# A change to a kernel

A Trainium2 kernel in raw Bass. Each change is traced through the code before it is run; then its result is given, and at the end why.

## The inputs

From the reference program:

~~~python
D_MODEL = 1024
BATCH = 1
SEQ = 1024
DEPTH = 1
DEC_BATCH = 8
DEC_SEQ = 8
PAST_LEN = 4096
PAGE_SIZE = 128
HEAD_DIM = 64
MIX_W = D_MODEL
H_A = 8
H_B = 4
H_C = 4
A_W = H_A * HEAD_DIM
B_W = H_B * HEAD_DIM
C_W = H_C * HEAD_DIM
DECAY_LORA = 32
AAA_LORA = 32
GATE_LORA = 96
A_SPLIT = (A_W, A_W, A_W, DECAY_LORA, AAA_LORA, GATE_LORA)
A_COLS = sum(A_SPLIT)
B_SPLIT = (B_W, B_W, B_W)
B_COLS = sum(B_SPLIT)
IDX_HEADS = 8
IDX_DIM = 64
C_SPLIT = (C_W, C_W, C_W, IDX_HEADS * IDX_DIM, IDX_DIM, IDX_HEADS)
C_COLS = sum(C_SPLIT)
W_IN = A_COLS + B_COLS + C_COLS
DIL_GROUPS = ((128, 1), (512, 4), (2048, 16))
WINDOW = max(w for w, _ in DIL_GROUPS)
TOPK_MAX = 256
Q_BLOCK = 128
N_BUCKETS = 32
REL_MAX_DIST = 4096
N_ATT_HEADS = H_B + H_C
D_FF = -(-(8 * D_MODEL) // (3 * 256)) * 256
PLE_DIM = 256
RMS_EPS = 1e-6
LN_EPS = 1e-5
GN_EPS = 64e-5
STATE_NAMES = ('a_wkv', 'a_shift', 'b_k', 'b_v', 'c_k', 'c_v', 'c_idx')
kernel_name = 'hymba_rwkv7_dilated_dsa_step'
~~~

The reference program's inputs, by name, type and shape:

~~~text
x_prompt: float32 [1, 1024, 1024]
x_sample: float32 [8, 8, 1024]
state_a_wkv: float32 [8, 1, 8, 64, 64]
state_a_shift: float32 [8, 1, 1696]
cache_b_k: float32 [8, 1, 2048, 4, 64]
cache_b_v: float32 [8, 1, 2048, 4, 64]
cache_c_k: float32 [320, 1, 128, 4, 64]
cache_c_v: float32 [320, 1, 128, 4, 64]
cache_c_idx: float32 [320, 1, 128, 64]
page_table: int32 [8, 32]
p_prompt: float32 [1, 1, 1024, 256]
p_sample: float32 [1, 8, 8, 256]
g_mix: float32 [1, 1024]
w_in: float32 [1, 1024, 3816]
mu_a: float32 [1, 1696]
w0_a: float32 [1, 512]
w2_a: float32 [1, 32, 512]
a0_a: float32 [1, 512]
a2_a: float32 [1, 32, 512]
g2_a: float32 [1, 96, 512]
kk_a: float32 [1, 512]
ka_a: float32 [1, 512]
rk_a: float32 [1, 8, 64]
lnx_g: float32 [1, 512]
lnx_b: float32 [1, 512]
idx_ln_g: float32 [1, 64]
idx_ln_b: float32 [1, 64]
rel_bias: float32 [32, 8]
w_out: float32 [1, 1024, 1024]
g_ffn: float32 [1, 1024]
w_gate: float32 [1, 1024, 2816]
w_up: float32 [1, 1024, 2816]
w_down: float32 [1, 2816, 1024]
g_ple: float32 [1, 1024]
w_ple_gate: float32 [1, 1024, 1024]
w_ple_proj: float32 [1, 256, 1024]
g_final: float32 [1024]
~~~

## The kernel

This version passes the check below. Parts that the changes do not touch are left out, as marked.

~~~python
from contextlib import ExitStack
import numpy as np
import concourse.bass as bass
from concourse import mybir
F32 = mybir.dt.float32
BF16 = mybir.dt.bfloat16
I32 = mybir.dt.int32
ALU = mybir.AluOpType
ACT = mybir.ActivationFunctionType
AX = mybir.AxisListType
P = 128
D_MODEL = 1024
SEQ = 1024
N_SEQ, DEC = 8, 8
# ... lines 15 to 17 left out
A_W, B_W, C_W = 512, 256, 256
# ... lines 19 to 22 left out
COL_QX = COL_C + 3 * C_W
# ... lines 24 to 28 left out
PAST = 4096
# ... lines 30 to 32 left out
KSEL = 256
NEG = -1e30
TAKEN = -3e38
PCH = 8
CHW = W_IN // PCH
def phase_input(nc, D):
    QT = SEQ // P
# ... lines 40 to 44 left out
        sb = lambda n, s, dt=F32: ctx.enter_context(nc.sbuf_tensor("i_" + n, s, dt))
        ps = lambda n, s: ctx.enter_context(nc.psum_tensor("i_" + n, s, F32))
        sem = lambda n: nc.alloc_semaphore("i_" + n)
# ... lines 48 to 52 left out
        ident = sb("ident", [P, P])
# ... lines 54 to 57 left out
        half = sb("half", [P, 1])
# ... lines 59 to 73 left out
        unsel = sb("unsel", [P, SEQ], BF16)
# ... lines 75 to 78 left out
        consts = sem("consts")
# ... lines 80 to 93 left out
        half_at = sem("half")
# ... lines 95 to 97 left out
        own_at = sem("own")
        unsel_at = sem("unsel")
        unsel_out = sem("unsel_out")
        score_out = sem("score_out")
        stored = [sem(f"stored{c}") for c in range(PCH)]
# ... lines 103 to 222 left out
                def own(ins):
                    own_n[0] += 1
                    ins.then_inc(own_at, 1)
                    dve.wait_ge(own_at, own_n[0])
# ... lines 227 to 260 left out
                def select(i, rounds):
                    L = P * (i + 1)
                    for r in rounds:
                        src = work if r else score
                        own(nc.vector.max(top8[:, :], src[:, 0:L]))
                        own(nc.vector.match_replace(work[:, 0:L], top8[:, :], src[:, 0:L], TAKEN))
# ... lines 267 to 344 left out
def phase_mlp(nc, D):
# ... lines 346 to 348 left out
    DC, DW = 4, D_MODEL // 4
    LAST = TILES - 1
    rows_of = lambda t: P if t < LAST else LIVE - LAST * P
    with ExitStack() as ctx:
        sb = lambda n, s, dt=F32: ctx.enter_context(nc.sbuf_tensor("m_" + n, s, dt))
        sem = lambda n: nc.alloc_semaphore("m_" + n)
# ... lines 355 to 364 left out
        ident = sb("ident", [P, P])
        gffn = sb("gffn", [P, KO])
        gple = sb("gple", [P, KO])
        half = sb("half", [P, 1])
# ... lines 369 to 421 left out
        units = [(0, t) for t in range(LAST)] + [(0, LAST)] + [(1, t) for t in range(LAST)] \
# ... lines 423 to 425 left out
        DBANKS = 5
# ... lines 427 to 557 left out
                def finish(t):
                    r = rows_of(t)
                    for b in range(2):
                        act.wait_ge(done, 2 * t + b + 1)
                        if t:
                            act.wait_ge(gated, 2 * t)
                        src = B[0:r, b, :] if t < LAST or b == 0 else B[64:P, b, :]
                        nc.scalar.activation(gate[0:r, 512 * b:512 * b + 512], src, ACT.Sigmoid).then_inc(sig_at, 1)
                    if t == LAST:
                        act.wait_ge(pp_done, 2 * t + 2)
                        nc.scalar.activation(ppx[0:64, :], B[64:P, 3, :], ACT.Copy).then_inc(ppx_at, 1)
                    act.wait_ge(summed, 2 * t + 2)
                    if t:
                        act.wait_ge(ms2_at, t)
                    act.wait_ge(squared, N1 + min(t + 2, N4))
                    nc.scalar.activation(junk[0:r, :], hres[0:r, t, :], ACT.Square, accum_out=ss2[0:r, :])\
                        .then_inc(squared2, 1)
# ... lines 575 to 867 left out
H_A = 8
# ... lines 869 to 877 left out
        self.eng, self.sem, self.n = eng, sem, 0
# ... lines 879 to 884 left out
        sb = lambda n, s, dt=F32: ctx.enter_context(nc.sbuf_tensor("a_" + n, s, dt))
# ... lines 886 to 888 left out
        self.last, self.unsel = sb("last", [P, SEQ]), sb("unsel", [P, SEQ], BF16)
# ... lines 890 to 893 left out
        self.S = {n: nc.alloc_semaphore("a_" + n) for n in names}
        self.nc, self.D = nc, D
    def load_first(self, sp):
        D, S = self.D, self.S
# ... lines 898 to 904 left out
        for dst, name in ((self.w2x, "w2x"), (self.a2x, "a2x"), (self.g2, "g2_a")):
# ... lines 906 to 908 left out
        nc, S = self.nc, self.S
# ... lines 910 to 924 left out
    chunks = lambda j: 1 if j == 0 else 2
# ... lines 926 to 931 left out
        sb = lambda n, s: ctx.enter_context(nc.sbuf_tensor("a_" + n, s, F32))
        ps = lambda n, s: ctx.enter_context(nc.psum_tensor("a_" + n, s, F32))
        sem = lambda n: nc.alloc_semaphore("a_" + n)
# ... lines 935 to 940 left out
        ident, low0, low0T, own = at("ident"), at("low0"), at("low0T"), at("own")
# ... lines 942 to 945 left out
        half = sb("half", [P, H_A])
# ... lines 947 to 949 left out
        kk, kksq, k2, ka, pv, rv, bv, qv = (sb(n, [P, A_W]) for n in ("kk", "kksq", "k2", "ka", "pv", "rv", "bv", "qv"))
# ... lines 951 to 961 left out
        N = sb("N", [P, 2, 2, A_W])
# ... lines 963 to 975 left out
        S = {n: sem(n) for n in (
            "st_in n_in v_in d dmu m lora loraT lT z sig cum exps kk sq ssk "
            "rsk kkn k2 p r b q rk bonus pown own owned bq pr evacB evacP mat mats LT1 L xt0 low vb lnb Wdone W Udone U Sdone "
            "Ydone yev ST yc ysq var rstd out stored cached stT stTe Zdone zev VUx Sxdone Sfin soT souT sout souted wkv "
            "const").split()}
# ... lines 981 to 1027 left out
                def store(j):
                    R, t0 = rows_of(j), row_at(j)
                    sp.wait_ge(S["out"], j + 1)
                    sp.dma_start(D["ymix"][t0:t0 + R, 0:A_W], out[0:R, :]).then_inc(S["stored"], 16)
# ... lines 1032 to 1470 left out
                def select(n):
                    for _, k in zip(range(n), rounds):
                        mix_.round_of(dve, k)
# ... lines 1474 to 1822 left out
def phase_mix(nc, D):
# ... lines 1824 to 1827 left out
FAR = PAST + DEC - 1
TCH, TCW = 9, 471
NT = TCH * TCW
SPAN = SEQ + P - 1
S_TOT = PAST + DEC
# ... lines 1833 to 1847 stand in the diff
    def bit(self, own, b):
        v, lo, hi = self.nc.vector, slice(0, 64), slice(64, P)
        cut = self.cut[:, :].bitcast(F32)
# ... lines 1851 to 1861 stand in the diff
            own(v.tensor_scalar(self.over[:, :], self.score[:, :], cut, None, ALU.is_gt, ALU.add,
                                accum_out=self.count[:, :]))
            own(v.tensor_copy(self.upper[:, :], self.count[hi, :]))
            own(v.tensor_scalar(self.upper[:, :], self.count[lo, :], self.upper[:, 0:1], None, ALU.add))
            own(v.tensor_scalar(self.room[lo, :], self.upper[:, :], -1.0, float(KSEL), ALU.mult, ALU.add))
        elif k == 1:
            own(v.tensor_scalar(self.same[:, :], self.score[:, :], cut, None, ALU.is_equal))
        elif k == 2:
            own(v.tensor_tensor_scan(self.rank[:, :], self.same[:, :], self.same[:, :], 0.0, ALU.add, ALU.max))
            own(v.tensor_tensor(self.upper[:, :], self.room[lo, :], self.rank[lo, self.width - 1:self.width], ALU.subtract))
            own(v.tensor_copy(self.room[hi, :], self.upper[:, :]))
        elif k == 3:
            own(v.scalar_tensor_tensor(self.same[:, :], self.rank[:, :], self.room[:, 0:1], self.same[:, :], ALU.is_le,
# ... lines 1875 to 1941 stand in the diff
                    sp.dma_start(bias[:, h, :], src).then_inc(table_in[h], 16)
                sp.dma_start(ident[:, :], D["ident"]).then_inc(S["consts"], 16)
                def load(i):
                    for kind, col in ((0, COL_B), (1, COL_C)):
# ... lines 1946 to 1949 left out
                sp.dma_start(kth.score[0:64, 0:S_HALF], D["s_score"][:, 0:S_HALF]).then_inc(s_score_in, 16)
                sp.dma_start(kth.score[64:P, :], D["s_score"][:, S_HALF:S_TOT]).then_inc(s_score_in, 16)
# ... lines 1952 to 2016 stand in the diff
                def own(ins):
# ... lines 2018 to 2131 stand in the diff
                        pe.wait_ge(table_in[h], 16)
# ... lines 2133 to 2139 stand in the diff
                    turn_rows(0, g)
# ... lines 2141 to 2156 stand in the diff
    CH = 2 * NCH
    KEYS = J * P
    TOT = KEYS + DEC
    COL = COL_C if sparse else COL_B
    KS, VS = 8, 12
    TURN_BANKS = (0, 1, 3, 4)
    LOGIT_BANKS = (2, 7)
    with ExitStack() as ctx:
        sb = lambda n, s, dt=F32: ctx.enter_context(nc.sbuf_tensor(f"{tag}_" + n, s, dt))
        sem = lambda n: nc.alloc_semaphore(f"{tag}_" + n)
        ident = sb("ident", [P, P])
# ... lines 2168 to 2173 left out
        bias = sb("bias", [P, TOT])
        logit = sb("logit", [P, 2, TOT])
# ... lines 2176 to 2178 left out
        PT = sb("PT", [P, 2, 4, P])
        PTn = sb("PTn", [DEC, P])
        mx = sb("mx", [P, 2, NCH + 1])
        nmx = sb("nmx", [P, 2])
        den = sb("den", [P, 2])
        rden = sb("rden", [P, 2])
# ... lines 2185 to 2188 left out
        turned, turned_out = sem("turned"), sem("turned_out")
        if sparse:
            spread = sb("spread", [P, 2, P])
            spreadb = sb("spreadb", [P, 2, P], BF16)
            unsel = sb("unsel", [P, TOT], BF16)
            pages = sb("pages", [P, N_SEQ], I32)
            part = sb("part", [P, 1])
            idx4 = sb("idx4", [P, N_SEQ], I32)
# ... lines 2197 to 2202 stand in the diff
        keysT_out = [sem(f"keysT_out{i}") for i in range(2)]
        K_in = [sem(f"K_in{n}") for n in range(KS)]
        V_in = [sem(f"V_in{n}") for n in range(VS)]
        def source(name, g, c, n):
            return D[name][4 * g + n].rearrange("(p j) w -> p j w", j=J)[:, 4 * c:4 * c + 4, :]
        with nc.Block() as block:
# ... lines 2209 to 2214 left out
            def load_small(eng):
                eng.dma_start(ident[:, :], D["ident"]).then_inc(new_in, 16)
                eng.dma_start(new[:, :], D["proj"][SEQ:SEQ + 64, COL:COL + B_COLS]).then_inc(new_in, 16)
                if sparse:
                    eng.dma_start(spread[:, :, :], D["spread"]).then_inc(spread_in, 16)
                    for k in range(2):
                        eng.dma_start(unsel[64 * k:64 * k + 64, :], D["s_unsel"]).then_inc(unsel_in, 16)
# ... lines 2222 to 2242 left out
                def values(numbers):
                    for k in numbers:
                        if k >= VS:
                            eng.wait_ge(S["pv"], (k - VS) // 4 + 1)
                        piece_dma(eng, "c_v" if sparse else "b_v", k, Vp[:, k % VS, :], V_in[k % VS])
# ... lines 2248 to 2252 left out
            def _(sp):
# ... lines 2254 to 2261 left out
                c0 = A_W + (B_W if sparse else 0)
                sp.dma_start(D["ymix"][SEQ + 64:ROWS, c0:c0 + B_W], D["x"][SEQ + 64:ROWS, 0:B_W])\
                    .then_inc(pad_stored, 16)
                for g in range(2):
                    sp.wait_ge(S["out"], g + 1)
                    r0 = SEQ + 32 * g
                    sp.dma_start(D["ymix"][r0:r0 + 32, c0:c0 + B_W], out[:, :]).then_inc(S["stored"], 16)
                sp.wait_ge(S["stored"], 32)
                sp.wait_ge(pad_stored, 16)
            @block.gpsimd
            def _(pool):
                nc.gpsimd.memset(Qb[:, :, :, :], 0.0).then_inc(zeroed, 1)
# ... lines 2274 to 2279 stand in the diff
                    load_small(act)
                    load_bias(act)
                    load_late(act)
# ... lines 2283 to 2289 left out
                def softmax(g):
                    act.wait_ge(S["nmx"], g + 1)
                    nc.scalar.activation(logit[:, g, :], logit[:, g, :], ACT.Exp, bias=nmx[:, g:g + 1],
                                         accum_out=den[:, g:g + 1]).then_inc(S["prob"], 1)
# ... lines 2294 to 2299 left out
                for k in range(CH):
                    act.wait_ge(S["probT"], k + 1)
                    if k >= 2:
                        act.wait_ge(S["pv"], k - 1)
                    nc.scalar.activation(PT[:, k % 2, :, :],
                                         B[:, TURN_BANKS[k % 4], :].rearrange("p (j q) -> p j q", j=4),
                                         ACT.Copy).then_inc(S["PT"], 1)
            @block.vector
            def _(dve):
                own_n = [0]
                def own(ins):
# ... lines 2311 to 2316 stand in the diff
                    if ch >= 2:
                        dve.wait_ge(S["products"], ch - 1)
                    nc.vector.tensor_copy(KpT[:, ch % 2, n, i, :], B[:, TURN_BANKS[b % 4], :])\
                        .then_inc(keysT_out[i], 1)
                def logits(g, c):
                    last, s = c == NCH, g * (NCH + 1) + c
                    cols = slice(KEYS, TOT) if last else slice(512 * c, 512 * c + 512)
                    b = bias[:, cols] if last else \
                        bias[:, 0:KEYS].rearrange("q (p j) -> q j p", j=J)[:, 4 * c:4 * c + 4, :]
                    w = DEC if last else 512
                    src, dst = B[:, LOGIT_BANKS[s % 2], 0:w], logit[:, g, cols]
                    if not last:
                        src, dst = (x.rearrange("q (j p) -> q j p", j=4) for x in (src, dst))
                    if last:
                        dve.wait_ge(S["newT"], g + 1)
                    else:
                        dve.wait_ge(S["products"], g * NCH + c + 1)
                    nc.vector.tensor_tensor_reduce(out=dst, in0=src, in1=b, scale=1.0, scalar=-3e38, op0=ALU.add,
                                                   op1=ALU.max, accum_out=mx[:, g, c:c + 1]).then_inc(S["logit"], 1)
# ... lines 2336 to 2340 left out
                def finish(g):
                    dve.wait_ge(S["prob"], g + 1)
                    own(nc.vector.reciprocal(rden[:, g:g + 1], den[:, g:g + 1]))
                    dve.wait_ge(S["PTn"], g + 1)
                    nc.vector.tensor_copy(PTn[:, :], B[0:DEC, 5, 0:P]).then_inc(S["rden"], 1)
                    dve.wait_ge(S["out_new"], g + 1)
                    if g == 0:
                        dve.wait_ge(masks_in, 32)
                    nc.vector.scalar_tensor_tensor(on[:, :], B[:, 6, 0:B_W], rden[:, g:g + 1], hmask[:, :], ALU.mult,
                                                   ALU.mult).then_inc(S["on"], 1)
                    dve.wait_ge(S["picked"], g + 1)
                    if g:
                        dve.wait_ge(S["stored"], 16)
                    nc.vector.tensor_copy(out[:, :], B[0:32, 5, 0:B_W]).then_inc(S["out"], 1)
# ... lines 2355 to 2366 left out
                for pair in range(2):
                    for k in range(2):
                        rows = slice(64 * k, 64 * k + 64)
                        h = 2 * pair + k
                        nc.vector.tensor_scalar(
                            Qb[rows, pair, :, 8 * h:8 * h + 8],
                            B[rows, 5, 64 * pair:64 * pair + 64].rearrange("p (n t) -> p n t", n=N_SEQ), 0.125, None,
                            ALU.mult).then_inc(turned_out, 1)
                    nc.vector.tensor_copy(KnT[:, pair, :], B[:, 5, P + 64 * pair:P + 64 * pair + 64])\
                        .then_inc(turned_out, 1)
                for ch in range(CH):
# ... lines 2378 to 2380 left out
                    if ch == 0:
                        dve.wait_ge(S["bias_in"], 16 * 4 * DEC)
                    if ch:
                        logits((ch - 1) // NCH, (ch - 1) % NCH)
# ... lines 2385 to 2390 stand in the diff
                finish(0)
                finish(1)
            @block.tensor
            def _(pe):
                mm_ = lambda o, l, r, s=True, e=True: nc.tensor.matmul(o, l, r, start=s, stop=e)
                tp = nc.tensor.transpose
# ... lines 2397 to 2451 left out
                def turn_probs(k):
                    g, c = k // NCH, k % NCH
                    if k >= 4:
                        pe.wait_ge(S["PT"], k - 3)
                    if c == 0:
                        pe.wait_ge(S["prob"], g + 1)
                    for j in range(4):
                        mm = tp(B[:, TURN_BANKS[k % 4], P * j:P * j + P], logit[:, g, 512 * c + P * j:512 * c + P * j + P],
                                ident[:, :])
                    mm.then_inc(S["probT"], 1)
# ... lines 2462 to 2491 left out
def phase_index_c(nc, D, mix_):
    J = PAST // P
    NQ = 4
    STEPS = NQ * N_SEQ
    TOT = PAST + DEC
    with ExitStack() as ctx:
        sb = lambda n, s, dt=F32: ctx.enter_context(nc.sbuf_tensor("x_" + n, s, dt))
        sem = lambda n: nc.alloc_semaphore("x_" + n)
# ... lines 2500 to 2504 left out
        table_out, stored = mix_.S["table_out"], mix_.S["score_out"]
        ident = sb("ident", [P, P])
# ... lines 2507 to 2527 left out
        with nc.Block() as block:
# ... lines 2529 to 2611 left out
            def _(pe):
# ... lines 2613 to 2644 left out
                for s in range(STEPS):
# ... lines 2646 to 2650 left out
                    mm_(B[:, 2 + s % 2, :], qd[:, s % N_SEQ, :], kxT[:, s % 2, :]).then_inc(products, 1)
# ... lines 2652 to 2657 left out
                pe.wait_ge(relun_at, 1)
                for n in range(N_SEQ):
# ... lines 2660 to 2667 stand in the diff
           "last_score": (P, SEQ), "s_score": (64, S_TOT)}
# ... lines 2669 to 2676 stand in the diff
    block = i[:, None] // 64 == i[None, :] // 64
    low = (i[:, None] < i[None, :]) & block
# ... lines 2679 to 2710 left out
    sparse = np.where(dist >= 0, 0.0, NEG)
# ... lines 2712 to 2762 left out
def program(nc, D, phases=None):
# ... lines 2764 to 2771 left out
    D = {n: nc.dram_tensor(n, a.shape, mybir.dt.from_np(a.dtype), kind="ExternalInput").ap()
         for n, a in arrays.items()}
    for n, shape in SCRATCH.items():
        D[n] = nc.dram_tensor(n, shape, F32, kind="Internal").ap()
    for n, shape in SCRATCH_BF16.items():
        D[n] = nc.dram_tensor(n, shape, BF16, kind="Internal").ap()
    for n, shape in OUTPUTS.items():
        D[n] = nc.dram_tensor(n, shape, F32, kind="ExternalOutput").ap()
# ... lines 2780 to 2796 left out
~~~

## The check

Each version is built for the chip and then run in the instruction-level simulator with its race detector on. The run must end, and the outputs must be finite and agree with the reference within bounds. A version can fail by a data race, a semaphore race, a deadlock, NaN or inf, wrong values, a read of memory that it has not written, or a refusal by the build. The simulator fills memory that was never written with NaN and refuses most reads of bytes that still belong to an earlier tile.

## Change 1, to the kernel above

~~~diff
--- before.py
+++ after.py
@@ -1833,15 +1833,24 @@
 S_HALF = PAST // 2
 S_BITS = 32
 S_STEPS = S_BITS + 5
+S_EARLY = 22
 class Kth:
     def __init__(self, nc, sb, tag, width):
         self.nc, self.width = nc, width
         self.score, self.same = sb(tag + "score", [P, width]), sb(tag + "same", [P, width])
         self.rank = sb(tag + "rank", [P, width])
         self.over = sb(tag + "over", [P, width], BF16)
-        self.cut, self.step = sb(tag + "cut", [P, 1], I32), sb(tag + "step", [64, 1], I32)
+        self.cut, self.move = sb(tag + "cut", [P, 1], I32), sb(tag + "move", [64, 1], I32)
         self.count, self.upper = sb(tag + "count", [P, 1]), sb(tag + "upper", [64, 1])
         self.room = sb(tag + "room", [P, 1])
+        self.unsel, self.fresh = sb(tag + "unsel", [P, S_HALF], BF16), sb(tag + "fresh", [P, DEC], BF16)
+    def step(self, own, k):
+        if k == 0:
+            self.start(own)
+        if k < S_BITS:
+            self.bit(own, S_BITS - 1 - k)
+        else:
+            self.finish(own, k - S_BITS)
     def start(self, own):
         own(self.nc.vector.memset(self.cut[:, :], 0))
         own(self.nc.vector.memset(self.score[0:64, S_HALF:self.width], -3.4028234e38))
@@ -1851,11 +1860,11 @@
         own(v.tensor_scalar(self.over[:, :], self.score[:, :], cut, None, ALU.is_ge, ALU.add, accum_out=self.count[:, :]))
         own(v.tensor_copy(self.upper[:, :], self.count[hi, :]))
         own(v.tensor_scalar(self.upper[:, :], self.count[lo, :], self.upper[:, 0:1], KSEL - 0.5, ALU.add, ALU.is_lt))
-        own(v.tensor_scalar(self.step[:, :], self.upper[:, :], float(2 ** b) if b < 31 else -1.0, None, ALU.mult))
-        own(v.scalar_tensor_tensor(self.cut[lo, :], self.step[:, :], 2 ** (b - 1) if b else 0, self.cut[lo, :],
+        own(v.tensor_scalar(self.move[:, :], self.upper[:, :], float(2 ** b) if b < 31 else -1.0, None, ALU.mult))
+        own(v.scalar_tensor_tensor(self.cut[lo, :], self.move[:, :], 2 ** (b - 1) if b else 0, self.cut[lo, :],
                                    ALU.bitwise_xor, ALU.bitwise_xor))
         own(v.tensor_scalar(self.cut[hi, :], self.cut[lo, :], 0, None, ALU.bitwise_xor))
-    def finish(self, own, k, unsel, fresh):
+    def finish(self, own, k):
         v, lo, hi = self.nc.vector, slice(0, 64), slice(64, P)
         cut = self.cut[:, :].bitcast(F32)
         if k == 0:
@@ -1875,67 +1884,69 @@
                                        ALU.mult))
             own(v.tensor_tensor(self.same[:, :], self.same[:, :], self.over[:, :], ALU.add))
         else:
-            own(v.tensor_scalar(unsel, self.same[:, 0:S_HALF].rearrange("q (p j) -> q j p", j=PAST // P), 0.5, NEG,
+            own(v.tensor_scalar(self.unsel[:, :].rearrange("q (j p) -> q j p", p=64),
+                                self.same[:, 0:S_HALF].rearrange("q (p j) -> q j p", j=PAST // P), 0.5, NEG,
                                 ALU.is_lt, ALU.mult))
-            own(v.tensor_scalar(fresh, self.same[hi, S_HALF:self.width], 0.5, NEG, ALU.is_lt, ALU.mult))
-def phase_prompt(nc, D):
+            own(v.tensor_scalar(self.fresh[hi, :], self.same[hi, S_HALF:self.width], 0.5, NEG, ALU.is_lt, ALU.mult))
+def phase_prompt(nc, D, kth):
     QT = SEQ // P
     FIRST = KSEL // P
     LAST = QT - 1
-    units = [(i, kind, h) for i in range(QT) for kind in range(2) for h in range(4)]
-    N = len(units)
+    pairs = [(i, kind, r) for i in range(QT) for kind in range(2) for r in range(2)]
+    M = len(pairs)
+    NG = 4
+    ROWS_AT = ((0, 1), (2,), (3,), ())
     with ExitStack() as ctx:
         sb = lambda n, s, dt=F32: ctx.enter_context(nc.sbuf_tensor("p_" + n, s, dt))
         ps = lambda n, s: ctx.enter_context(nc.psum_tensor("p_" + n, s, F32))
         sem = lambda n: nc.alloc_semaphore("p_" + n)
         ident = sb("ident", [P, P])
         identb = sb("identb", [P, P], BF16)
+        flip = sb("flip", [P, P])
         bias = sb("bias", [P, 8, SPAN])
         rows = sb("rows", [P, 2, 2, 2 * B_W])
-        KT = sb("KT", [64, 8, SEQ])
+        KT = sb("KT", [P, 4, SEQ])
         V = sb("V", [P, QT, 2, B_W])
-        QTt = sb("QTt", [64, 2, 8, P])
-        logit = sb("logit", [P, 2, SEQ])
-        prob = sb("prob", [P, 2, SEQ])
-        PT = sb("PT", [P, 2, QT, P])
+        QTt = sb("QTt", [P, 2, 4, P])
+        prob = sb("prob", [P, 2, 2, SEQ])
+        PT = sb("PT", [P, 2, 2, QT, P])
         unsel = sb("unsel", [P, 2, SEQ], BF16)
-        kth = Kth(nc, sb, "s_", S_HALF + DEC)
-        s_unsel = sb("s_unsel", [P, S_HALF], BF16)
-        s_fresh = sb("s_fresh", [P, DEC], BF16)
-        mx = sb("mx", [P, 2])
-        nmx = sb("nmx", [P, 2])
-        den = sb("den", [P, 2, 4])
-        rden = sb("rden", [P, 2, 4])
+        mx = sb("mx", [P, 2, 2])
+        nmx = sb("nmx", [P, 2, 2])
+        den = sb("den", [P, 4, 4])
+        rden = sb("rden", [P, 4, 4])
+        outT = sb("outT", [P, 2, P])
         out = sb("out", [P, 2, B_W])
         psS = ps("psS", [P, 2, 1024])
         psP = ps("psP", [P, 2, 512])
-        psO = ps("psO", [P, 2, 512])
+        psO = ps("psO", [P, 2, P])
+        psR = ps("psR", [P, 2, P])
         S = {n: sem(n) for n in (
-            "consts identb turned_out logits logit nmx prob PT pv rden out own s_steps probT_bank").split()}
+            "consts identb rowsT rows_out logits logit nmx prob probT PT pv outT rden own").split()}
         rows_in = [sem(f"rows_in{u}") for u in range(2)]
         unsel_in = [sem(f"unsel_in{u}") for u in range(2)]
-        V_in = sem("V_in")
-        s_score_in, s_unsel_out = sem("s_score_in"), sem("s_unsel_out")
-        turns = sem("turns")
+        V_in, s_score_in, flip_in, flipped = (sem(n) for n in ("V_in", "s_score_in", "flip_in", "flipped"))
         stored = [sem(f"stored{u}") for u in range(2)]
-        NG = 4
-        probT_no, banks = {}, 0
-        for n, (i, _, _) in enumerate(units):
-            for b in range(i // 4 + 1):
-                probT_no[n, b] = banks
-                banks += 1
-        flip = prob[:, 0, 0:P]
-        chunks = [(h, c0, min(512, SPAN - c0)) for h in range(8) for c0 in range(0, SPAN, 512)]
-        flip_in, flipped = sem("flip_in"), sem("flipped")
         table_in = [sem(f"table_in{h}") for h in range(8)]
         flipped_out = [sem(f"flipped_out{e}") for e in range(2)]
+        probT_no, outs_no, banks = {}, {}, 0
+        for m, (i, _, _) in enumerate(pairs):
+            if m >= 3 and m % 2:
+                outs_no[m // 2 - 1] = banks
+                banks += 1
+            for u in range(2):
+                for b in range(i // 4 + 1):
+                    probT_no[m, u, b] = banks
+                    banks += 1
+        outs_no[M // 2 - 1] = banks
+        chunks = [(h, c0, min(512, SPAN - c0)) for h in range(8) for c0 in range(0, SPAN, 512)]
         def flipped_chunk(m):
             h, c0, w = chunks[m]
             return psS[:, m % 4 // 2, m % 2 * 512:m % 2 * 512 + w], bias[:, h, c0:c0 + w]
         with nc.Block() as block:
             @block.sync
             def _(sp):
-                sp.dma_start(flip, D["flip"]).then_inc(flip_in, 16)
+                sp.dma_start(flip[:, :], D["flip"]).then_inc(flip_in, 16)
                 for h in range(8):
                     t = D["table"][h, FAR - SEQ - P + 2:FAR - SEQ - P + 3]
                     src = bass.AP(t.tensor, t.offset, [[1, P], [1, SPAN]])
@@ -1952,65 +1963,91 @@
                 for kind, col in ((0, COL_B + 2 * B_W), (1, COL_C + 2 * C_W)):
                     sp.dma_start(V[:, :, kind, :],
                                  D["proj"][0:SEQ, col:col + B_W].rearrange("(i p) n -> p i n", p=P)).then_inc(V_in, 16)
+                def store(i):
+                    for kind in range(2):
+                        sp.wait_ge(S["PT"], outs_no[2 * i + kind] + 1)
+                        sp.dma_start(D["ymix"][i * P:(i + 1) * P, A_W + kind * B_W:A_W + (kind + 1) * B_W],
+                                     out[:, kind, :]).then_inc(stored[kind], 16)
                 for i in range(QT):
                     if i >= FIRST:
-                        sp.wait_ge(S["logits"], 8 * (i - 1))
+                        sp.wait_ge(S["logits"], 4 * (i - 1))
                         sp.dma_start(unsel[:, i % 2, 0:(i + 1) * P], D["unsel"][i * P:(i + 1) * P, 0:(i + 1) * P])\
                             .then_inc(unsel_in[i % 2], 16)
                     if i + 2 < QT:
-                        sp.wait_ge(turns, NG * (i + 1))
+                        sp.wait_ge(S["rowsT"], NG * (i + 1))
                         load(i + 2)
-                    if i == LAST:
-                        sp.wait_ge(S["s_steps"], 1)
-                        to = D["s_unsel"][:, 0:PAST].rearrange("q (j h p) -> h q j p", h=2, p=64)
-                        for half in range(2):
-                            sp.dma_start(to[half], s_unsel[64 * half:64 * half + 64, :].rearrange("q (j p) -> q j p", p=64))\
-                                .then_inc(s_unsel_out, 16)
-                        sp.dma_start(D["s_unsel"][:, PAST:S_TOT], s_fresh[64:P, :]).then_inc(s_unsel_out, 16)
-                    for kind in range(2):
-                        n = 2 * i + kind
-                        sp.wait_ge(S["out"], n + 1)
-                        sp.dma_start(D["ymix"][i * P:(i + 1) * P, A_W + kind * B_W:A_W + (kind + 1) * B_W],
-                                     out[:, kind, :]).then_inc(stored[kind], 16)
+                    if i:
+                        store(i - 1)
+                store(LAST)
                 for kind in range(2):
                     sp.wait_ge(stored[kind], 16 * QT)
-                sp.wait_ge(s_unsel_out, 48)
             @block.scalar
             def _(act):
-                def turned_rows(i, g):
-                    act.wait_ge(turns, NG * i + g + 1)
-                    src = psO[0:64, 1, :].rearrange("p (h t) -> p h t", h=4)
-                    kind = g // 2
-                    if g % 2 == 0:
-                        ins = nc.scalar.activation(QTt[:, i % 2, 4 * kind:4 * kind + 4, :], src, ACT.Copy, scale=0.125)
+                def rows_evac(i, g):
+                    kind, key = g // 2, g % 2
+                    act.wait_ge(S["rowsT"], NG * i + g + 1)
+                    if key:
+                        ins = nc.scalar.activation(KT[:, 2 * kind:2 * kind + 2, i * P:(i + 1) * P], psR[:, :, :], ACT.Copy)
                     else:
-                        ins = nc.scalar.activation(KT[:, 4 * kind:4 * kind + 4, i * P:(i + 1) * P], src, ACT.Copy)
-                    ins.then_inc(S["turned_out"], 1)
+                        ins = nc.scalar.activation(QTt[:, i % 2, 2 * kind:2 * kind + 2, :], psR[:, :, :], ACT.Copy,
+                                                   scale=0.125)
+                    ins.then_inc(S["rows_out"], 1)
+                def exponent(m, u):
+                    i, kind, r = pairs[m]
+                    L, g = P * (i + 1), m // 2
+                    act.wait_ge(S["nmx"], 2 * m + u + 1)
+                    if r == 0 and u == 0 and g >= 4:
+                        act.wait_ge(S["rden"], g - 3)
+                    nc.scalar.activation(prob[:, m % 2, u, 0:L], prob[:, m % 2, u, 0:L], ACT.Exp,
+                                         bias=nmx[:, m % 2, u:u + 1],
+                                         accum_out=den[:, g % 4, 2 * r + u:2 * r + u + 1]).then_inc(S["prob"], 1)
+                def probs_evac(m, u):
+                    i = pairs[m][0]
+                    for b in range(i // 4 + 1):
+                        w, no = min(4, i + 1 - 4 * b), probT_no[m, u, b]
+                        act.wait_ge(S["probT"], no + 1)
+                        if m >= 2:
+                            act.wait_ge(S["pv"], m - 1)
+                        nc.scalar.activation(PT[:, m % 2, u, 4 * b:4 * b + w, :],
+                                             psP[:, no % 2, 0:w * P].rearrange("p (j q) -> p j q", j=w),
+                                             ACT.Copy).then_inc(S["PT"], 1)
+                def outs_evac(g):
+                    act.wait_ge(S["pv"], 2 * g + 2)
+                    if g:
+                        act.wait_ge(S["probT"], outs_no[g - 1] + 1)
+                    nc.scalar.activation(outT[:, :, :], psO[:, :, :], ACT.Copy)\
+                        .then_inc(S["outT"], 1)
+                def finished(g):
+                    i, kind, _ = pairs[2 * g]
+                    no = outs_no[g]
+                    act.wait_ge(S["probT"], no + 1)
+                    act.wait_ge(S["rden"], g + 1)
+                    if i >= 1:
+                        act.wait_ge(stored[kind], 16 * i)
+                    for h in range(4):
+                        ins = nc.scalar.activation(out[:, kind, 64 * h:64 * h + 64], psP[:, no % 2, 64 * h:64 * h + 64],
+                                                   ACT.Copy, scale=rden[:, g % 4, h:h + 1])
+                    ins.then_inc(S["PT"], 1)
                 for m in range(1, len(chunks), 2):
                     act.wait_ge(flipped, m + 1)
                     src, dst = flipped_chunk(m)
                     nc.scalar.activation(dst, src, ACT.Copy).then_inc(flipped_out[1], 1)
                 for g in range(NG):
-                    turned_rows(0, g)
-                for n, (i, kind, h) in enumerate(units):
-                    L = P * (i + 1)
-                    act.wait_ge(S["nmx"], n + 1)
-                    if n >= 2:
-                        act.wait_ge(S["probT_bank"], probT_no[n - 2, units[n - 2][0] // 4] + 1)
-                    if h == 0 and i >= 1:
-                        act.wait_ge(S["rden"], 2 * i + kind - 1)
-                    nc.scalar.activation(prob[:, n % 2, 0:L], logit[:, n % 2, 0:L], ACT.Exp, bias=nmx[:, n % 2:n % 2 + 1],
-                                         accum_out=den[:, kind, h:h + 1]).then_inc(S["prob"], 1)
-                    for b in range(i // 4 + 1):
-                        w = min(4, i + 1 - 4 * b)
-                        act.wait_ge(S["probT_bank"], probT_no[n, b] + 1)
-                        if n >= 2:
-                            act.wait_ge(S["pv"], n - 1)
-                        nc.scalar.activation(PT[:, n % 2, 4 * b:4 * b + w, :],
-                                             psP[:, probT_no[n, b] % 2, 0:w * P].rearrange("p (j q) -> p j q", j=w),
-                                             ACT.Copy).then_inc(S["PT"], 1)
-                    if kind == 0 and i < LAST:
-                        turned_rows(i + 1, h)
+                    rows_evac(0, g)
+                for m, (i, kind, r) in enumerate(pairs):
+                    exponent(m, 0)
+                    exponent(m, 1)
+                    if m >= 3 and m % 2:
+                        finished(m // 2 - 1)
+                    probs_evac(m, 0)
+                    if m and pairs[m - 1][2]:
+                        outs_evac(m // 2 - 1)
+                    for g in ROWS_AT[m % 4]:
+                        if i < LAST:
+                            rows_evac(i + 1, g)
+                    probs_evac(m, 1)
+                outs_evac(M // 2 - 1)
+                finished(M // 2 - 1)
             @block.vector
             def _(dve):
                 own_n = [0]
@@ -2018,114 +2055,111 @@
                     own_n[0] += 1
                     ins.then_inc(S["own"], 1)
                     dve.wait_ge(S["own"], own_n[0])
-                def logits(n):
-                    i, kind, h = units[n]
+                def logits(m, u):
+                    i, kind, r = pairs[m]
                     L = P * (i + 1)
-                    dve.wait_ge(S["logits"], n + 1)
-                    if n >= 2:
-                        dve.wait_ge(S["prob"], n - 1)
+                    dve.wait_ge(S["logits"], m + 1)
+                    if m >= 2:
+                        dve.wait_ge(S["probT"], probT_no[m - 2, u, pairs[m - 2][0] // 4] + 1)
                     off = SEQ - i * P - P
                     nc.vector.tensor_tensor_reduce(
-                        out=logit[:, n % 2, 0:L], in0=psS[:, n % 2, 0:L],
-                        in1=bias[:, 4 * kind + h, off + P - 1:off + P - 1 + L],
-                        scale=1.0, scalar=-3e38, op0=ALU.add, op1=ALU.max, accum_out=mx[:, n % 2:n % 2 + 1])\
+                        out=prob[:, m % 2, u, 0:L], in0=psS[:, u, 0:L],
+                        in1=bias[:, 4 * kind + 2 * r + u, off + P - 1:off + P - 1 + L],
+                        scale=1.0, scalar=-3e38, op0=ALU.add, op1=ALU.max, accum_out=mx[:, m % 2, u:u + 1])\
                         .then_inc(S["logit"], 1)
-                    dve.wait_ge(S["logit"], n + 1)
-                    nc.vector.tensor_scalar(nmx[:, n % 2:n % 2 + 1], mx[:, n % 2:n % 2 + 1], -1.0, None, ALU.mult)\
+                    dve.wait_ge(S["logit"], 2 * m + u + 1)
+                    nc.vector.tensor_scalar(nmx[:, m % 2, u:u + 1], mx[:, m % 2, u:u + 1], -1.0, None, ALU.mult)\
                         .then_inc(S["nmx"], 1)
-                def finish(i, kind):
-                    n = 8 * i + 4 * kind + 3
-                    dve.wait_ge(S["prob"], n + 1)
-                    nc.vector.reciprocal(rden[:, kind, :], den[:, kind, :]).then_inc(S["rden"], 1)
-                    dve.wait_ge(S["rden"], 2 * i + kind + 1)
-                    dve.wait_ge(S["pv"], n + 1)
-                    if i >= 1:
-                        dve.wait_ge(stored[kind], 16 * i)
-                    nc.vector.tensor_tensor(out[:, kind, :].rearrange("p (h e) -> p h e", h=4),
-                                            psO[:, 0, 0:B_W].rearrange("p (h e) -> p h e", h=4),
-                                            rden[:, kind, :].unsqueeze(2).to_broadcast([P, 4, 64]), ALU.mult)\
-                        .then_inc(S["out"], 1)
-                def select_sample(k):
-                    if k == 0:
-                        kth.start(own)
-                        dve.wait_ge(s_score_in, 32)
-                    if k < S_BITS:
-                        kth.bit(own, S_BITS - 1 - k)
-                    else:
-                        kth.finish(own, k - S_BITS, s_unsel[:, :].rearrange("q (j p) -> q j p", p=64), s_fresh[64:P, :])
-                    if k == S_STEPS - 1:
-                        nc.vector.memset(kth.count[:, :], 0.0).then_inc(S["s_steps"], 1)
+                def finish(g):
+                    dve.wait_ge(S["prob"], 4 * g + 4)
+                    nc.vector.reciprocal(rden[:, g % 4, :], den[:, g % 4, :]).then_inc(S["rden"], 1)
                 weight = [0]
-                for i, _, _ in units:
+                for i, _, _ in pairs:
                     weight.append(weight[-1] + i + 1)
-                steps_at = [min(S_STEPS, (S_STEPS + 1) * w // weight[N - 8]) for w in weight]
+                steps_at = [S_EARLY * w // weight[M] for w in weight]
                 for m in range(0, len(chunks), 2):
                     dve.wait_ge(flipped, m + 1)
                     src, dst = flipped_chunk(m)
                     nc.vector.tensor_copy(dst, src).then_inc(flipped_out[0], 1)
                 dve.wait_ge(S["consts"], 16)
                 nc.vector.tensor_copy(identb[:, :], ident[:, :]).then_inc(S["identb"], 1)
-                for n, (i, kind, h) in enumerate(units):
-                    logits(n)
-                    for k in range(steps_at[n], steps_at[n + 1]):
-                        select_sample(k)
-                    if h == 1 and n >= 4:
-                        finish(*units[n - 2][0:2])
-                finish(LAST, 1)
+                for m in range(M):
+                    logits(m, 0)
+                    logits(m, 1)
+                    if m >= 2 and m % 2 == 0:
+                        finish(m // 2 - 1)
+                    for k in range(steps_at[m], steps_at[m + 1]):
+                        if k == 0:
+                            dve.wait_ge(s_score_in, 32)
+                        kth.step(own, k)
+                finish(M // 2 - 1)
             @block.tensor
             def _(pe):
+                mm_ = lambda o, l, r, s=True, e=True: nc.tensor.matmul(o, l, r, start=s, stop=e)
+                tp = nc.tensor.transpose
+                halves = (slice(0, 64), slice(64, P))
                 def turn_rows(i, g):
+                    kind, key = g // 2, g % 2
                     if g == 0:
                         pe.wait_ge(rows_in[i % 2], 32 * (i // 2 + 1))
                     if i or g:
-                        pe.wait_ge(S["turned_out"], NG * i + g)
-                    for j in range(4):
-                        col = g % 2 * B_W + 64 * j
-                        mm = nc.tensor.transpose(psO[0:64, 1, j * P:(j + 1) * P],
-                                                 rows[:, i % 2, g // 2, col:col + 64], ident[:, :])
-                    mm.then_inc(turns, 1)
-                def product(n):
-                    i, kind, h = units[n]
+                        pe.wait_ge(S["rows_out"], NG * i + g)
+                    for r in range(2):
+                        col = key * B_W + P * r
+                        mm = tp(psR[:, r, :], rows[:, i % 2, kind, col:col + P], ident[:, :])
+                    mm.then_inc(S["rowsT"], 1)
+                def product(m):
+                    i, kind, r = pairs[m]
                     L = P * (i + 1)
-                    if n >= 2:
-                        pe.wait_ge(S["logit"], n - 1)
-                    if kind == 0 and h == 0:
-                        pe.wait_ge(S["turned_out"], NG * (i + 1))
+                    if m:
+                        pe.wait_ge(S["logit"], 2 * m)
+                    if kind == 0 and r == 0:
+                        pe.wait_ge(S["rows_out"], NG * (i + 1))
                     masked = kind == 1 and i >= FIRST
-                    if masked and h == 0:
+                    if masked and r == 0:
                         pe.wait_ge(unsel_in[i % 2], 16 * ((i - FIRST) // 2 + 1))
                     for c0 in range(0, L, 512):
                         w = min(512, L - c0)
-                        dst = psS[:, n % 2, c0:c0 + w]
-                        mm = nc.tensor.matmul(dst, QTt[:, i % 2, 4 * kind + h, :], KT[:, 4 * kind + h, c0:c0 + w],
-                                              start=True, stop=not masked)
+                        for u in range(2):
+                            mm = mm_(psS[:, u, c0:c0 + w], QTt[halves[u], i % 2, 2 * kind + r, :],
+                                     KT[halves[u], 2 * kind + r, c0:c0 + w], True, not masked)
                         if masked:
-                            mm = nc.tensor.matmul(dst, identb[:, :], unsel[:, i % 2, c0:c0 + w], start=False,
-                                                  stop=True)
+                            for u in range(2):
+                                mm = mm_(psS[:, u, c0:c0 + w], identb[:, :], unsel[:, i % 2, c0:c0 + w], False, True)
                     mm.then_inc(S["logits"], 1)
-                def turn_probs(n):
-                    i = units[n][0]
-                    pe.wait_ge(S["prob"], n + 1)
+                def turn_probs(m, u):
+                    i = pairs[m][0]
+                    pe.wait_ge(S["prob"], 2 * m + u + 1)
                     for b in range(i // 4 + 1):
-                        w, m = min(4, i + 1 - 4 * b), probT_no[n, b]
-                        if m >= 2:
-                            pe.wait_ge(S["PT"], m - 1)
+                        w, no = min(4, i + 1 - 4 * b), probT_no[m, u, b]
+                        if no >= 2:
+                            pe.wait_ge(S["PT"], no - 1)
                         for j in range(w):
                             c = (4 * b + j) * P
-                            mm = nc.tensor.transpose(psP[:, m % 2, j * P:(j + 1) * P], prob[:, n % 2, c:c + P],
-                                                     ident[:, :])
-                        mm.then_inc(S["probT_bank"], 1)
-                def values(n):
-                    i, kind, h = units[n]
-                    pe.wait_ge(S["PT"], probT_no[n, i // 4] + 1)
-                    if n == 0:
+                            mm = tp(psP[:, no % 2, j * P:(j + 1) * P], prob[:, m % 2, u, c:c + P], ident[:, :])
+                        mm.then_inc(S["probT"], 1)
+                def values(m):
+                    i, kind, r = pairs[m]
+                    g = m // 2
+                    pe.wait_ge(S["PT"], probT_no[m, 1, i // 4] + 1)
+                    if m == 0:
                         pe.wait_ge(V_in, 32)
-                    if h == 0 and n >= 4:
-                        pe.wait_ge(S["out"], n // 4)
+                    if r == 0 and g >= 1:
+                        pe.wait_ge(S["outT"], g)
                     for j in range(i + 1):
-                        mm = nc.tensor.matmul(psO[:, 0, 64 * h:64 * h + 64], PT[:, n % 2, j, :],
-                                              V[:, j, kind, 64 * h:64 * h + 64], start=(j == 0), stop=(j == i))
+                        for u in range(2):
+                            h = 2 * r + u
+                            mm = mm_(psO[halves[u], r, :], V[:, j, kind, 64 * h:64 * h + 64],
+                                     PT[:, m % 2, u, j, :], j == 0, j == i)
                     mm.then_inc(S["pv"], 1)
+                def turn_outs(g):
+                    no = outs_no[g]
+                    pe.wait_ge(S["outT"], g + 1)
+                    if no >= 2:
+                        pe.wait_ge(S["PT"], no - 1)
+                    for r in range(2):
+                        mm = tp(psP[:, no % 2, P * r:P * r + P], outT[:, r, :], ident[:, :])
+                    mm.then_inc(S["probT"], 1)
                 pe.wait_ge(flip_in, 16)
                 for m, (h, c0, w) in enumerate(chunks):
                     if c0 == 0:
@@ -2133,7 +2167,7 @@
                     if m >= 4:
                         pe.wait_ge(flipped_out[m % 2], m // 2 - 1)
                     src, _ = flipped_chunk(m)
-                    nc.tensor.matmul(src, flip, bias[:, h, c0:c0 + w], start=True, stop=True).then_inc(flipped, 1)
+                    mm_(src, flip[:, :], bias[:, h, c0:c0 + w]).then_inc(flipped, 1)
                 pe.wait_ge(S["consts"], 16)
                 pe.wait_ge(S["identb"], 1)
                 for g in range(NG):
@@ -2141,16 +2175,22 @@
                 for e in range(2):
                     pe.wait_ge(flipped_out[e], len(chunks) // 2)
                 product(0)
-                for n, (i, kind, h) in enumerate(units):
-                    if n + 1 < N:
-                        product(n + 1)
-                    if kind == 0 and i < LAST:
-                        turn_rows(i + 1, h)
-                    turn_probs(n)
-                    if n:
-                        values(n - 1)
-                values(N - 1)
-def phase_sample(nc, D, sparse):
+                for m, (i, kind, r) in enumerate(pairs):
+                    if m + 1 < M:
+                        product(m + 1)
+                    if m >= 3 and m % 2:
+                        turn_outs(m // 2 - 1)
+                    if i < LAST and ROWS_AT[m % 4]:
+                        turn_rows(i + 1, ROWS_AT[m % 4][0])
+                    turn_probs(m, 0)
+                    if m:
+                        values(m - 1)
+                    if i < LAST and ROWS_AT[m % 4][1:]:
+                        turn_rows(i + 1, ROWS_AT[m % 4][1])
+                    turn_probs(m, 1)
+                values(M - 1)
+                turn_outs(M // 2 - 1)
+def phase_sample(nc, D, sparse, kth=None):
     tag = "c" if sparse else "b"
     J = (PAST if sparse else WB) // P
     NCH = J // 4
@@ -2197,6 +2237,8 @@
             idx = sb("pieces", [P, N_SEQ, NCH], I32)
             idx_in, idx_at = sem("idx_in"), sem("idx")
             spread_in, unsel_in, spread_at = sem("spread_in"), sem("unsel_in"), sem("spread")
+        else:
+            s_steps, s_unsel_out = sem("s_steps"), sem("s_unsel_out")
         pad_stored = sem("pad_stored")
         names = "bias_in keysT products logit nmx prob probT PT pv newT PTn out_new rden on picked out stored own".split()
         S = {n: sem(n) for n in names}
@@ -2274,6 +2316,14 @@
                 if sparse:
                     pool.wait_ge(idx_at, NCH + 1)
                     load_pieces(pool)
+                else:
+                    pool.wait_ge(s_steps, 1)
+                    to = D["s_unsel"][:, 0:PAST].rearrange("q (j h p) -> h q j p", h=2, p=64)
+                    for half in range(2):
+                        pool.dma_start(to[half], kth.unsel[64 * half:64 * half + 64, :].rearrange("q (j p) -> q j p", p=64))\
+                            .then_inc(s_unsel_out, 16)
+                    pool.dma_start(D["s_unsel"][:, PAST:S_TOT], kth.fresh[64:P, :]).then_inc(s_unsel_out, 16)
+                    pool.wait_ge(s_unsel_out, 48)
             @block.scalar
             def _(act):
                 if not sparse:
@@ -2311,6 +2361,12 @@
                     own_n[0] += 1
                     ins.then_inc(S["own"], 1)
                     dve.wait_ge(S["own"], own_n[0])
+                steps = iter(range(S_EARLY, S_STEPS))
+                def select(count):
+                    for _, k in zip(range(count), steps):
+                        kth.step(own, k)
+                        if k == S_STEPS - 1:
+                            nc.vector.memset(kth.count[:, :], 0.0).then_inc(s_steps, 1)
                 def evac_keys(k, i):
                     ch, n, b = k // 4, k % 4, 2 * k + i
                     dve.wait_ge(S["keysT"], b + 1)
@@ -2385,6 +2441,8 @@
                         if c == 0:
                             logits(g - 1, NCH)
                             greatest(g - 1)
+                    if not sparse:
+                        select(2)
                 logits(1, NCH - 1)
                 logits(1, NCH)
                 greatest(1)
@@ -2660,8 +2718,11 @@
                     mm = mm_(B[0:64, 5, 0:DEC], Wb[0:64, n, 0:64], relun[:, n * DEC:(n + 1) * DEC], n == 0,
                              n == N_SEQ - 1)
                 mm.then_inc(new_weighed, 1)
-def phase_sample_b(nc, D):
-    phase_sample(nc, D, False)
+def phase_attend(nc, D):
+    with ExitStack() as ctx:
+        kth = Kth(nc, lambda n, s, dt=F32: ctx.enter_context(nc.sbuf_tensor(n, s, dt)), "k_", S_HALF + DEC)
+        phase_prompt(nc, D, kth)
+        phase_sample(nc, D, False, kth)
 def phase_sample_c(nc, D):
     phase_sample(nc, D, True)
 SCRATCH = {"table": (8, NT), "ymix": (ROWS, D_MODEL), "h1": (ROWS, D_MODEL),
@@ -2669,8 +2730,8 @@
 SCRATCH_BF16 = {"unsel": (SEQ, SEQ), "s_unsel": (64, S_TOT)}
 OUTPUTS = {"proj": (ROWS, W_IN), "y": (ROWS, D_MODEL), "o_wkv_p": (8, 64, 64), "o_wkv_s": (N_SEQ, 8, 64, 64),
            "o_bk": (N_SEQ, WB, B_W), "o_bv": (N_SEQ, WB, B_W)}
-PHASES = {"input": phase_input, "mix": phase_mix, "prompt": phase_prompt,
-          "sample_b": phase_sample_b, "sample_c": phase_sample_c, "mlp": phase_mlp}
+PHASES = {"input": phase_input, "mix": phase_mix, "attend": phase_attend,
+          "sample_c": phase_sample_c, "mlp": phase_mlp}
 def mix_constants(a):
     f = np.float32
     i = np.arange(P)
~~~

### Trace

1. Hunks in order.
- `Kth`: `step` attribute renamed `move`; owns `unsel`, `fresh`; new method `step(own, k)`; `finish` loses two arguments; `S_EARLY = 22`.
- `phase_prompt` setup: 32 head pairs replace 64 units; `KT`, `QTt` hold two heads on 128 partitions; `logit` folded into `prob`; `PT`, `den`, `rden` resized; new `flip`, `outT`; PSUM `psO`, `psR` are [P, 2, 128]; one numbering `probT_no`/`outs_no`.
- sync: `store`, waits on `PT`, `rowsT`, `logits`; the `s_unsel` store leaves.
- scalar: `rows_evac`, `exponent`, `probs_evac`, `outs_evac`, `finished`.
- vector: `logits(m, u)`, `finish(g)`, 22 selection steps.
- tensor: row-tiled `product`, transposed `values`, `turn_outs`.
- `phase_sample`: `s_steps`, `s_unsel_out`, Pool store, `select(2)`.
- `phase_attend` replaces two phases.

2. Space. Prompt bytes per partition: bias 36832, rows 8192, KT, V, prob and PT 16384 each, QTt and unsel 4096 each, out 2048, outT 1024, the identities and flip 1280: 123104 before small tiles. Kth has width 2056: 3 x 8224 + 4112 + 4096 + 16 plus scalars, about 32.9 KB. The total is near 156 KB, below the 208 KiB limit. In dense sampling Kth comes on top. The sparse variant of the same function already carries 8192 (bias) + 16384 (logit) + 8208 (unsel) + 1536 (spread) + 324 (indices), which is more than 32916. Space gives no fault there on the printed lines.

3. Does the shared bank numbering agree on both engines? For m=3 the table gives `outs_no[0]`, then (3,0), (3,1). Tensor issues `turn_outs(0)`, `turn_probs(3,0)`, `turn_probs(3,1)`; Scalar issues `finished(0)`, `probs_evac(3,0)`, `probs_evac(3,1)`. The last group is 15, after the loop on all sides. One `probT` and one `PT` increment belong to each number, and `PT >= no - 1` frees bank `no % 2`.

4. Operands. `rows[..., key*B_W+P*r : +P]` transposed puts head 2r+u at partitions 64u. `product` uses `QTt[halves[u]]` with `KT[halves[u]]`, both at start 0 or 64, into `psS[:, u]`: banks 0-1 for u=0, 2-3 for u=1. Different row tiles of one tiling mode collide in one bank and quadrant when nothing orders them; here they target different banks. The mask matmul uses the full array in the same bank as its own start, in issue order on one engine, and its row group overlaps both halves; the Trainium skill has matmuls starting and completing in program order.

5. `values`: lhsT is V [128, 64], rhs is PT [128, 128], output `psO[halves[u], r, :]`. Can the interleaved starts lose sums? u=0 writes quadrants 0-1 and u=1 quadrants 2-3; the zero region of a start is bank x written quadrants (the Trainium skill, PSUM), so the two open groups are independent. The r=1 start clears bits of the r=0 columns, but that group finished in the previous `values`; data stay. `turn_outs` then gives query rows with column 64(2r+u)+d, matching `out[:, kind, 64*h...]`.

6. Scalar and Tensor at m=2: Tensor does product(3), turn_rows(1,3), turn_probs(2,0), values(1), turn_probs(2,1). Scalar does exponent x2, probs_evac(2,0), outs_evac(0) waiting `pv >= 2`, rows_evac(1,3), probs_evac(2,1). values(1) needs only the evacuation of (1,1), made in trip 1. At m=3 `turn_outs(0)` needs `outT >= 1`, already issued. At m=4 `turn_rows(2,1)` needs rows_evac(2,0), which sits behind outs_evac(1), itself needing values(3), just before `turn_rows(2,1)` on Tensor. No cycle.

7. A two-bank trip, m=17 (i=4): outs number k, then k+1, k+2. Bank k+2 needs `PT >= k+1`, that is `finished(7)`. It waits for `rden >= 8`; Vector runs finish(7) at m=16, and exponent(17,1) needs only product(17), issued in Tensor trip 16. It moves. Final: outs_evac(15) waits pv 32, given by values(31).

8. Is `prob` overwritten early? `logits(m, u)` waits for the last `probT` of (m-2, u), which follows the Exp in place and the reads of `nmx`. `psS` has one pair buffer, and `product(m)` waits `logit >= 2m`. `PT[m%2]` is guarded by `pv >= m-1`; `den[g%4]` by `rden >= g-3`; rden is rewritten after `prob >= 4g+4`, far behind `finished(g-4)` in Scalar's strict FIFO. `outT` is rewritten after `turn_outs(g-1)`; `psO` after `outT >= g`. `QTt[(i+1)%2]` is rewritten in trips 4i and 4i+1, after product(4i) completed.

9. Sync queue: trip i loads rows i+2 before `store(i-1)`, whose last wait is met in Scalar trip 4i+1. `finished` for row i waits `stored[kind] >= 16*i`, met by `store(i-1)`, whose inputs are earlier. `unsel[i%2]` reload waits `logits >= 4*(i-1)`, all products of row i-2. Each `stored[kind]` has one DMA in flight. `finished` increments only on its fourth activation; the other three precede it in the FIFO and write disjoint columns.

10. Selection: `steps_at` ends at 22*w//w = 22, so k=0..21 run in the prompt. `s_score_in >= 32` precedes k=0; `start` writes columns 2048:2056 of the low half, which no load covers. In sampling `range(22, 37)` has 15 steps; CH is 8 if WB is 2048 (that constant is left out), giving 16 slots. `zip(range(count), steps)` exhausts the range first, so no step is dropped: k=36 falls in the eighth trip and increments `s_steps`. Every Kth write is followed by an `own` wait, so state persists across phases, and Pool's read follows them. Its three stores make 48, waited. Each half is 64 x 32 runs, 2048 descriptors, within ring size by count. `sample_c` reads `s_unsel` in a later phase.

11. PSUM placement: does `psR` share a bank with `psO`? Each is 1 KiB. At m=1, rows_evac(1,2) may read psR while values(0) writes psO; sharing a bank would collide. The sum is 4+2+1+1 = 8 banks if each tensor takes a bank. The raw allocator's padding is not printed, and the Trainium skill does not say.

12. The barrier between the two Blocks in `phase_attend` is also not printed. Every prompt engine's last work is covered by the chain into `stored`; Vector's own steps it also waits on itself.

13. No printed line yields a fault. The riskiest new accesses are rows_evac on psR beside `values` on psO, safe when each has its bank, and the in-place `prob` reuse, closed by the `probT_no[m - 2, u, ...]` wait. The forecast is a pass, with a PSUM bank conflict as the main alternative.

Verdict before the run: it passes the check (chance of passing: 77 in 100).

### Result

The version passed the check. It also gave the right result on a Trainium2 chip.

## Why change 1 passed

A near version failed with a data race:

~~~text
PsumBankConflict: PSUM bank conflict (core 0): DVE READ(p_psR) and the earlier PE WRITE(p_psR) both use PSUM bank 7, partitions 0-31, and nothing orders them: the earlier instruction is PE instruction #3300 and engine DVE is only synchronized with PE instructions through #3292.
Prior Instruction I-10443 :  PE Matmult out=[dt.float32@p_psR_set+128:[[512, 128], [1, 128]]] in=[dt.float32@p_ident_set:[[128, 128], [1, 128]], dt.float32@p_rows_set+128:[[2048, 128], [1, 128]]] start_tensor_calc=True stop_tensor_calc=True is_transpose=True tile_size=(128, 128) tile_position=(0, 0)  update:S[p_rowsT]++1
[cut]
~~~

From that version to this one (the hunks that bear on the fault; 6 others are left out):

~~~diff
--- before.py
+++ after.py
@@ -1915,13 +1915,13 @@
         nmx = sb("nmx", [P, 2, 2])
         den = sb("den", [P, 4, 4])
-        rden = sb("rden", [P, 4])
+        rden = sb("rden", [P, 4, 4])
         outT = sb("outT", [P, 2, P])
         out = sb("out", [P, 2, B_W])
         psS = ps("psS", [P, 2, 1024])
         psP = ps("psP", [P, 2, 512])
-        psO = ps("psO", [P, 4, P])
-        psR = ps("psR", [P, 2, 2, P])
+        psO = ps("psO", [P, 2, P])
+        psR = ps("psR", [P, 2, P])
         S = {n: sem(n) for n in (
-            "consts identb rowsT rows_out logits logit nmx prob probT PT pv outT turned_out rden out own").split()}
+            "consts identb rowsT rows_out logits logit nmx prob probT PT pv outT rden own").split()}
         rows_in = [sem(f"rows_in{u}") for u in range(2)]
         unsel_in = [sem(f"unsel_in{u}") for u in range(2)]
@@ -1930,10 +1930,14 @@
         table_in = [sem(f"table_in{h}") for h in range(8)]
         flipped_out = [sem(f"flipped_out{e}") for e in range(2)]
-        probT_no, banks = {}, 0
+        probT_no, outs_no, banks = {}, {}, 0
         for m, (i, _, _) in enumerate(pairs):
+            if m >= 3 and m % 2:
+                outs_no[m // 2 - 1] = banks
+                banks += 1
             for u in range(2):
                 for b in range(i // 4 + 1):
                     probT_no[m, u, b] = banks
                     banks += 1
+        outs_no[M // 2 - 1] = banks
         chunks = [(h, c0, min(512, SPAN - c0)) for h in range(8) for c0 in range(0, SPAN, 512)]
         def flipped_chunk(m):
@@ -2008,7 +2015,18 @@
                     act.wait_ge(S["pv"], 2 * g + 2)
                     if g:
-                        act.wait_ge(S["turned_out"], g)
-                    nc.scalar.activation(outT[:, :, :], psO[:, 2 * (g % 2):2 * (g % 2) + 2, :], ACT.Copy)\
+                        act.wait_ge(S["probT"], outs_no[g - 1] + 1)
+                    nc.scalar.activation(outT[:, :, :], psO[:, :, :], ACT.Copy)\
                         .then_inc(S["outT"], 1)
+                def finished(g):
+                    i, kind, _ = pairs[2 * g]
+                    no = outs_no[g]
+                    act.wait_ge(S["probT"], no + 1)
+                    act.wait_ge(S["rden"], g + 1)
+                    if i >= 1:
+                        act.wait_ge(stored[kind], 16 * i)
+                    for h in range(4):
+                        ins = nc.scalar.activation(out[:, kind, 64 * h:64 * h + 64], psP[:, no % 2, 64 * h:64 * h + 64],
+                                                   ACT.Copy, scale=rden[:, g % 4, h:h + 1])
+                    ins.then_inc(S["PT"], 1)
                 for m in range(1, len(chunks), 2):
                     act.wait_ge(flipped, m + 1)
@@ -2051,15 +2072,6 @@
                         .then_inc(S["nmx"], 1)
                 def finish(g):
-                    i, kind, _ = pairs[2 * g]
                     dve.wait_ge(S["prob"], 4 * g + 4)
-                    nc.vector.reciprocal(rden[:, :], den[:, g % 4, :]).then_inc(S["rden"], 1)
-                    dve.wait_ge(S["rden"], g + 1)
-                    dve.wait_ge(S["turned_out"], g + 1)
-                    if i >= 1:
-                        dve.wait_ge(stored[kind], 16 * i)
-                    nc.vector.tensor_tensor(out[:, kind, :].rearrange("p (h e) -> p h e", h=4),
-                                            psR[:, 1, :, :].rearrange("p r (u e) -> p (r u) e", u=2),
-                                            rden[:, :].unsqueeze(2).to_broadcast([P, 4, 64]), ALU.mult)\
-                        .then_inc(S["out"], 1)
+                    nc.vector.reciprocal(rden[:, g % 4, :], den[:, g % 4, :]).then_inc(S["rden"], 1)
                 weight = [0]
                 for i, _, _ in pairs:
@@ -2096,5 +2107,5 @@
                     for r in range(2):
                         col = key * B_W + P * r
-                        mm = tp(psR[:, 0, r, :], rows[:, i % 2, kind, col:col + P], ident[:, :])
+                        mm = tp(psR[:, r, :], rows[:, i % 2, kind, col:col + P], ident[:, :])
                     mm.then_inc(S["rowsT"], 1)
                 def product(m):
@@ -2134,19 +2145,20 @@
                     if m == 0:
                         pe.wait_ge(V_in, 32)
-                    if r == 0 and g >= 2:
-                        pe.wait_ge(S["outT"], g - 1)
+                    if r == 0 and g >= 1:
+                        pe.wait_ge(S["outT"], g)
                     for j in range(i + 1):
                         for u in range(2):
                             h = 2 * r + u
-                            mm = mm_(psO[halves[u], 2 * (g % 2) + r, :], V[:, j, kind, 64 * h:64 * h + 64],
+                            mm = mm_(psO[halves[u], r, :], V[:, j, kind, 64 * h:64 * h + 64],
                                      PT[:, m % 2, u, j, :], j == 0, j == i)
                     mm.then_inc(S["pv"], 1)
                 def turn_outs(g):
+                    no = outs_no[g]
                     pe.wait_ge(S["outT"], g + 1)
-                    if g:
-                        pe.wait_ge(S["out"], g)
+                    if no >= 2:
+                        pe.wait_ge(S["PT"], no - 1)
                     for r in range(2):
-                        mm = tp(psR[:, 1, r, :], outT[:, r, :], ident[:, :])
-                    mm.then_inc(S["turned_out"], 1)
+                        mm = tp(psP[:, no % 2, P * r:P * r + P], outT[:, r, :], ident[:, :])
+                    mm.then_inc(S["probT"], 1)
                 pe.wait_ge(flip_in, 16)
                 for m, (h, c0, w) in enumerate(chunks):
~~~

The easiest place to break is the PSUM bank that receives the transposed outputs. Two different engines must never be in one bank and quadrant unordered, even at disjoint columns; the Trainium skill states this and the message applies it.

In the near version `turn_outs` wrote `psR[:, 1, r, :]` and Vector's `finish` read it, while `turn_rows` wrote `psR[:, 0, r, :]` of the same 2 KiB tensor. Before that write, Tensor waited for `rows_out`, which Scalar increments, so nothing held it behind Vector's read. The message names this pair: a transpose into `p_psR_set+128` from `p_rows_set+128`, and `DVE READ(p_psR)`, in bank 7, with DVE synchronized only through #3292, not #3300.

Here `psR` serves only `turn_rows`. The outputs go to `psP[:, no % 2, P * r:P * r + P]`, numbered by `outs_no` among the probability turns. `pe.wait_ge(S["PT"], no - 1)` holds each reuse until Scalar has evacuated the bank, and `finished` reads it on Scalar.

In `values`, `pe.wait_ge(S["outT"], g)` holds Tensor's refill of the `psO` bank until Scalar has read it.

The trace in hindsight. The forecast was right. Steps 3, 7 and 8 decided it.

Step 7: "exponent(17,1) needs only product(17)" is false: it waits `nmx >= 36`, hence Vector's `logits(17, 1)`, which also waits for the last `probT` of pair 15, u=1. That turn is issued in Tensor trip 15, so no cycle arises.

Step 10: "Every Kth write is followed by an `own` wait" is false: the last `memset` of `kth.count` increments only `s_steps`. Pool reads `unsel` and `fresh`, so it does no harm.

Step 2's sparse comparison and step 10's 16 slots rest on the left-out `WB`; its figures 8192 and 16384 are excesses over the dense case. Step 11's doubt, `psR` sharing a bank with `psO`, and step 12's barrier rested on unprinted code; the pass supports separate banks and ordered phases.

To carry over. When a rewrite puts two producer-consumer streams in one PSUM bank and quadrant, check that each Tensor write is ordered against the reads by every other engine of any column there, not only those by the reader of its own columns; a shared numbering with one evacuation count gives that order.
